# A change to a kernel

A Trainium2 kernel in raw Bass. Each change is traced through the code before it is run; then its result is given, and at the end why.

## The inputs

From the reference program:

~~~python
D_MODEL = 1024
BATCH = 1
SEQ = 512
DEPTH = 2
HEAD_DIM = 64
A_HEADS = 8
A_KV_HEADS = 2
B_HEADS = 8
B_KV_HEADS = 2
IDX_HEADS = 8
IDX_DIM = 64
WINDOW = 128
BLOCK = 128
TOPK_MAX = 256
ROPE_THETA = 10000.0
D_FF = ((-(-8 * D_MODEL // 3)) + 255) // 256 * 256
ALPHA = (2.0 * DEPTH) ** 0.25
BETA = (8.0 * DEPTH) ** -0.25
A_Q = A_HEADS * HEAD_DIM
A_KV = A_KV_HEADS * HEAD_DIM
B_Q = B_HEADS * HEAD_DIM
B_KV = B_KV_HEADS * HEAD_DIM
I_Q = IDX_HEADS * IDX_DIM
I_K = IDX_DIM
I_W = IDX_HEADS
_PIECES = [A_Q, A_KV, A_KV, B_Q, B_KV, B_KV, I_Q, I_K]
SPLITS = [int(v) for v in np.cumsum(_PIECES)]
D_IN = SPLITS[-1] + I_W
kernel_name = "hybrid_swa_sink_dsa_deepnorm_adaln"
_drawn_inputs = setup_inputs
def setup_inputs(seed: int = 0) -> dict:
    key = jax.random.key(seed)
    ks = jax.random.split(key, 20)
    f32 = jnp.float32
    nrm = lambda k, shape, s: jax.random.normal(k, shape, f32) * s
    x = nrm(ks[0], (BATCH, SEQ, D_MODEL), 1.0)
    c = nrm(ks[1], (BATCH, D_MODEL), 1.0)
    offset = jax.random.randint(ks[2], (BATCH, 1), 0, 1024, dtype=jnp.int32)
    positions = offset + jnp.arange(SEQ, dtype=jnp.int32)[None, :]
    w_ada = nrm(ks[3], (DEPTH, D_MODEL, 6 * D_MODEL), 0.5 * D_MODEL ** -0.5)
    b_ada = nrm(ks[4], (DEPTH, 6 * D_MODEL), 0.01)
    col_scale = np.ones((D_IN,), np.float32)
    col_scale[SPLITS[1]:SPLITS[2]] = BETA
    col_scale[SPLITS[4]:SPLITS[5]] = BETA
    w_in = nrm(ks[5], (DEPTH, D_MODEL, D_IN), D_MODEL ** -0.5) * jnp.asarray(col_scale)
    attn_sinks = nrm(ks[6], (DEPTH, A_HEADS), 1.0)
    g_a = 1.0 + nrm(ks[7], (DEPTH, A_Q), 0.02)
    g_b = 1.0 + nrm(ks[8], (DEPTH, B_Q), 0.02)
    w_o = nrm(ks[9], (DEPTH, A_Q + B_Q, D_MODEL), BETA * (A_Q + B_Q) ** -0.5)
    ln1_g = 1.0 + nrm(ks[10], (DEPTH, D_MODEL), 0.02)
    ln1_b = nrm(ks[11], (DEPTH, D_MODEL), 0.02)
    w_gate = nrm(ks[12], (DEPTH, D_MODEL, D_FF), D_MODEL ** -0.5)
    w_up = nrm(ks[13], (DEPTH, D_MODEL, D_FF), D_MODEL ** -0.5)
    w_down = nrm(ks[14], (DEPTH, D_FF, D_MODEL), BETA * D_FF ** -0.5)
    ln2_g = 1.0 + nrm(ks[15], (DEPTH, D_MODEL), 0.02)
    ln2_b = nrm(ks[16], (DEPTH, D_MODEL), 0.02)
    return {"x": x, "c": c, "positions": positions, "w_ada": w_ada, "b_ada": b_ada,
            "w_in": w_in, "attn_sinks": attn_sinks, "g_a": g_a, "g_b": g_b, "w_o": w_o,
            "ln1_g": ln1_g, "ln1_b": ln1_b, "w_gate": w_gate, "w_up": w_up, "w_down": w_down,
            "ln2_g": ln2_g, "ln2_b": ln2_b}
def setup_inputs(seed=0):
    import zlib
    import numpy as np
    out = dict(_drawn_inputs(seed))
    spreads = {}
    factors = {'attn_sinks': 4.013, 'g_a': 6.032, 'g_b': 5.72}
    for name, (base, spread) in spreads.items():
        noise = np.random.default_rng([zlib.crc32(name.encode()), seed]).standard_normal(out[name].shape)
        drawn = base * np.exp(spread * noise) if base else spread * noise
        out[name] = __import__('jax').numpy.asarray(drawn.astype(out[name].dtype))
    for name, factor in factors.items():
        out[name] = (out[name] * factor).astype(out[name].dtype)
    return out
~~~

## The kernel

This version passes the check below. Parts that the changes do not touch are left out, as marked.

~~~python
from contextlib import ExitStack
import numpy as np
import concourse.bass as bass
from concourse import mybir
F32 = mybir.dt.float32
F32R = mybir.dt.float32r
I32 = mybir.dt.int32
ALU = mybir.AluOpType
ACT = mybir.ActivationFunctionType
P = 128
D_MODEL, SEQ, DEPTH = 1024, 512, 2
HD = 64
HEADS = 8
# ... lines 14 to 20 left out
T = SEQ // P
KD = D_MODEL // P
HALF = D_MODEL // 2
FC = D_FF // P
FG = (12, FC - 12)
PW = 1024
CW = (512, 328, 512, 256, 512)
CK = (2, 2, 2, 4, 2)
CP = tuple(KD // k for k in CK)
C0P = tuple(sum(CP[:c]) for c in range(5))
WO_P = sum(CP)
GU_P = (WO_P + 8, WO_P + 8 + 2 * FG[0] + FG[0])
DN_P = (GU_P[0] + 2 * FG[0], GU_P[1] + 2 * FG[1])
NP = DN_P[1] + FG[1]
RING = 4
assert NP % RING == 0 and NP == 92 and D_MODEL == 1024 and SEQ == 512
PHASES = [(C0P[c], CP[c]) for c in range(5)] + [(WO_P, 4), (WO_P + 4, 4)]
# ... lines 38 to 43 left out
IDX_TILES = (3, 2, 1)
WO0_ORDER = (0, 3, 1, 2)
SC_AT = (None, 0, 256, 640)
SC_W = 1152
# ... lines 48 to 70 left out
ROUND_TILES = {i: [t for t in IDX_TILES if i in ROUNDS_AT[t]] for i in range(64)}
MASKS_AT = {36: (1,), 41: (3,), 54: (2,)}
SH1, SC1, SH2, SC2, GT1, GT2 = range(6)
# ... lines 74 to 83 stand in the diff
CUT = -3.1e38
NEG = -1.0e38
def keys_of(unit):
# ... lines 87 to 89 left out
def build_trunk(nc, x, c_col, positions, inv_freq, weights, w_ada, b_ada, b_gate, ln_col, ln_row, sinks, g_col, out):
    with ExitStack() as ctx:
        def sb(name, shape, dt=F32, on=ctx):
            return on.enter_context(nc.sbuf_tensor(name, shape, dt))
        def sem(name):
            return ctx.enter_context(nc.semaphore(name))
        bank = [ctx.enter_context(nc.psum_tensor(f"bank{i}", [P, 512], F32)) for i in range(8)]
        w_raw = sb("w_raw", [P, RING, PW])
        w_hi = sb("w_hi", [P, RING, PW], F32R)
        w_lo = sb("w_lo", [P, RING, PW], F32R)
        xs = sb("xs", [P, T, D_MODEL])
        hT_hi = sb("hT_hi", [P, KD, SEQ], F32R)
        hT_lo = sb("hT_lo", [P, KD, SEQ], F32R)
        scratch = sb("scratch", [P, PW])
        ada_w = sb("ada_w", [P, RING, PW])
        ada_acc = sb("ada_acc", [P, 2, PW])
# ... lines 106 to 108 left out
        ident = sb("ident", [P, P])
# ... lines 110 to 113 left out
        cc = sb("cc", [P, 2, KD])
        modb = sb("modb", [P, 6 * DEPTH, KD])
        mod = sb("mod", [P, 6 * DEPTH, KD])
        lnc = sb("lnc", [P, 2 * DEPTH, 2, KD])
        hcoef = sb("hcoef", [P, 2 * DEPTH, 2, KD])
        gcol = sb("gcol", [P, DEPTH, 2, 4])
        nsink = sb("nsink", [P, DEPTH, HEADS])
# ... lines 121 to 133 left out
        with ExitStack() as att:
# ... lines 135 to 142 left out
            scores = sb("scores", [P, SC_W], on=att)
# ... lines 144 to 146 left out
        angles = pq[:, 1, 0:2]
        queries = qT[:].rearrange("p a b s -> p (a b s)")
        keys = kT[:].rearrange("p a b s -> p (a b s)")
        first_ada = [ada_w[:, n, :] for n in range(RING)]
# ... lines 151 to 154 left out
        first_ada += [pk[:].rearrange("p t n -> p (t n)"), g_row[:]]
        with ExitStack() as ffn:
            gu_hi = sb("gu_hi", [P, FG[0], SEQ], F32R, on=ffn)
            gu_lo = sb("gu_lo", [P, FG[0], SEQ], F32R, on=ffn)
            silu_g = sb("silu_g", [P, 2, SEQ], on=ffn)
            gu = sb("gu", [P, 2, SEQ], on=ffn)
# ... lines 161 to 167 stand in the diff
        pos_in = sem("pos_in")
        row_in = sem("row_in")
        c_in = sem("c_in")
# ... lines 171 to 174 left out
        hi_ready = sem("hi_ready")
        lo_ready = sem("lo_ready")
        piece_used = sem("piece_used")
# ... lines 178 to 180 left out
        h_scaled_dve = sem("h_scaled_dve")
        h_scaled_act = sem("h_scaled_act")
        h_hi = sem("h_hi")
        h_lo = sem("h_lo")
# ... lines 185 to 222 left out
        gu_lo_ready = sem("gu_lo_ready")
        ada_used = sem("ada_used")
        ada_half = sem("ada_half")
# ... lines 226 to 231 stand in the diff
        late_coef = sem("late_coef")
        late_transposed = sem("late_transposed")
        late_scaled_dve = sem("late_scaled_dve")
        late_scaled_act = sem("late_scaled_act")
        late_hi = sem("late_hi")
        late_lo = sem("late_lo")
# ... lines 238 to 242 left out
        rope_angle = sem("rope_angle")
        rope_table = sem("rope_table")
        def mod_column(g, k, n):
# ... lines 246 to 253 stand in the diff
            return g % 2 if g < 5 else int(g not in (9, 11))
        def converted(l, p):
            return l * NP + p + 1
# ... lines 257 to 266 left out
        def wait_phase(eng, l, q, t):
            if place(q, t) < T - 1:
                eng.wait_ge(tile_done, l * 33 + 3 * q + place(q, t) + 1)
            else:
                eng.wait_ge(piece_used, used(l, PHASES[q][0] + PHASES[q][1] - 1))
        def dve_chunks(stage, t):
            return 0 if stage > 0 and t < 2 else 4
        def scaled_dve(stage, t):
            return t + 1 if stage == 0 else T + 2 * (stage - 1) + max(t - 1, 0)
        def h_part(stage, t):
            return gt_row if stage == 0 and t % 2 else scratch
# ... lines 278 to 282 left out
        def at_tile(stage, t):
            return T * stage + t + 1
# ... lines 285 to 339 left out
        def _(sp):
            for n in range(2 * KD):
                sp.dma_start(first_ada[n][:, 0:EARLY], w_ada[n // KD, n % KD][:, 0:EARLY])\
                    .then_inc(ada_first_in[n], 16)
            def load_x(t):
# ... lines 345 to 360 stand in the diff
                    sp.wait_ge(lo_ready, i * RING + (s - RING + 1))
                    sp.dma_start(w_raw[:, s, :], weights[i * RING + s]).then_inc(raw_in[s], 16)
            for t in range(T):
                for half in range(2):
                    sp.wait_ge(out_ready, 2 * t + half + 1)
                    cols = slice(half * HALF, (half + 1) * HALF)
                    sp.dma_start(out[t][:, cols], xs[:, t, cols]).then_inc(out_done, 16)
            sp.wait_ge(out_done, 16 * 2 * T)
        @block.gpsimd
        def _(pool):
            fetched = [2 * KD]
            def ada_fetch(upto):
                while fetched[0] < upto:
# ... lines 374 to 377 left out
                    pool.dma_start(ada_w[:, n % RING, :], w_ada[n // KD, n % KD]).then_inc(ada_in[n % RING], 16)
# ... lines 379 to 423 left out
            def ln_rows(stage):
                if stage > 1:
                    pool.wait_ge(affine_done, at_tile(stage - 2, T - 1))
# ... lines 427 to 429 left out
            nc.gpsimd.memset(ident[:], 0.0).then_inc(pool_step, 1)
# ... lines 431 to 439 left out
            summed = 0
            for part, cols in enumerate((slice(0, EARLY), LATE)):
# ... lines 442 to 448 stand in the diff
                                                first_ada[n if i else first][:, cols], ALU.add)\
                            .then_inc(ada_summed, 1)
# ... lines 451 to 507 left out
        def _(pe):
# ... lines 509 to 516 left out
            def transpose_x(stage, t, b0):
# ... lines 518 to 520 left out
                else:
                    pe.wait_ge(xhat_ready, at_tile(stage - 1, t))
                if t >= 2:
                    pe.wait_ge(h_scaled_dve, scaled_dve(stage, t - 2))
                    pe.wait_ge(h_scaled_act, at_tile(stage, t - 2))
# ... lines 526 to 529 left out
            def reduce_mod(g, b):
                pe.wait_ge(ada_used, (g + 1) * KD)
                for k in range(KD):
                    m = pe.matmul(bank[b][:, k:k + 1], ada_acc[:, g % 2, k * P:(k + 1) * P], ones[:, 0:1],
                                  start=True, stop=True)
# ... lines 535 to 559 stand in the diff
                                          start=not vector and g == 0 and k == KE, stop=vector,
                                          skip_group_check=True)
                        if vector:
                            m.then_inc(mod_reduced, 1)
            def early_transpose(t):
                pe.wait_ge(x_in[t], 16)
                pe.wait_ge(consts, 4)
                if t == 1:
                    pe.wait_ge(early_taken, 2)
                if t >= 2:
# ... lines 570 to 584 stand in the diff
                    pe.matmul(bank[7][:, 0:2 * P], ident[:], band[:], start=True, stop=True)
            def spread_gate(l, which, b):
                g = ADA_ORDER.index((l, (GT1, GT2)[which]))
                pe.wait_ge(ada_used, (g + 1) * KD)
                for half in range(2):
                    m = pe.matmul(bank[b + half][:], ones[:], ada_acc[:, acc_of(g), half * 512:(half + 1) * 512],
                                  start=True, stop=True)
                m.then_inc(gt_spread, 1)
            def fresh_piece(dst, l, p, a_hi, a_lo, rows, k0, nk, width, first, last):
                s = slot(l, p)
                pe.wait_ge(hi_ready, converted(l, p))
# ... lines 596 to 599 left out
                pe.wait_ge(lo_ready, converted(l, p))
# ... lines 601 to 605 left out
            def accumulate(l, q, j0, j1, a_hi, a_lo, nk, width, wait_tile, wait_rows=None):
                p0, n = PHASES[q]
# ... lines 608 to 628 left out
            def finish_tile(l, q, t, a_hi, a_lo, wait_tile):
                p0, n = PHASES[q]
# ... lines 631 to 648 left out
            def project_first(l):
                p0, n = PHASES[0]
                def block(t, j):
# ... lines 652 to 665 left out
                    if t == T - 1:
                        m.then_inc(piece_used, 1)
# ... lines 668 to 675 left out
            def open_first():
                p0, n = PHASES[0]
                def product(t, k, a, w, first=False, last=False):
                    at = (k % CK[0]) * CW[0]
                    return pe.matmul(bank[BANKS[0] + t][:], a[:, k, t * P:(t + 1) * P],
                                     w[:, slot(0, p0 + k // CK[0]), at:at + CW[0]], start=first, stop=last)
                def pairs(t, j, a, w):
# ... lines 683 to 740 stand in the diff
                    else:
                        if l == 0:
# ... lines 743 to 745 left out
                accumulate(l, c, j0, j1, hT_hi, hT_lo, CK[c], CW[c], wait_tile)
            def finish_queries(l, t):
                p0, n = PHASES[2]
                rows = slice(t * P, (t + 1) * P)
                for j in range(2, n):
                    if t == 0:
                        wait_piece(l, p0 + j)
# ... lines 753 to 758 left out
                    if t == T - 1:
                        m.then_inc(piece_used, 1)
# ... lines 761 to 906 left out
            def out_first(l, t):
                p0, n = PHASES[WO0]
# ... lines 909 to 951 left out
            def gate_up(l, g):
# ... lines 953 to 982 left out
                def product(j, cols):
                    s = (s0 + j) % RING
                    for k in range(KD):
                        w = slice(k * P, (k + 1) * P)
                        m = split_product(bank[b0 + j][:, cols], w_hi[:, s, w], w_lo[:, s, w],
                                          hT_hi[:, k, cols], hT_lo[:, k, cols], k == 0, k == KD - 1)
                    return m
# ... lines 990 to 1013 left out
            def down(l, g, half):
                q = DN00 + 2 * g + half
                last = (g, half) == (1, 1)
# ... lines 1017 to 1019 left out
                def wait_tile(t):
# ... lines 1021 to 1024 left out
                    elif q == DN00 and t == T - 1:
                        pe.wait_ge(mod_taken, ADA_COLUMNS)
# ... lines 1027 to 1041 left out
                for t in range(T):
                    finish_tile(l, q, t, gu_hi, gu_lo, wait_tile)
                    if l + 1 < DEPTH and t > 0:
# ... lines 1045 to 1057 stand in the diff
                if l == 0:
                    open_first()
                else:
# ... lines 1061 to 1113 left out
        def _(act):
            conv = [0]
            def convert(l, upto):
                while conv[0] < min(l * NP + upto, DEPTH * NP):
                    p = conv[0]
                    if WO_P <= p % NP < WO_P + 8:
                        act.wait_ge(weight_gained, 8 * l + p % NP - WO_P + 1)
                    else:
                        act.wait_ge(raw_in[p % RING], 16 * (p // RING + 1))
                    act.wait_ge(piece_used, p + 1)
                    nc.scalar.activation(w_hi[:, p % RING, :], w_raw[:, p % RING, :], ACT.Copy).then_inc(hi_ready, 1)
                    conv[0] += 1
            def build_h(stage, t, b0, upto):
# ... lines 1127 to 1134 left out
                for k in range(dve_chunks(stage, t), KD):
                    m = nc.scalar.activation(h_part(stage, t)[:, k * P:(k + 1) * P],
                                             bank[b0 + 2 * (t % 2) + k // 4][:, (k % 4) * P:(k % 4 + 1) * P],
                                             ACT.Identity, scale=hcoef[:, stage, 0, k:k + 1],
                                             bias=hcoef[:, stage, 1, k:k + 1])
# ... lines 1140 to 1146 left out
            def evacuate(l, c, t):
# ... lines 1148 to 1155 left out
                elif c == 1:
# ... lines 1157 to 1163 left out
                    nc.scalar.activation(wi[:, t, :], src[:, HD + 2 * P:HD + 2 * P + HEADS], ACT.Copy,
                                         scale=HEADS ** -0.5 * HD ** -0.5).then_inc(proj_evac, 1)
# ... lines 1166 to 1185 left out
            def relu(l, i, h):
                act.wait_ge(idx_scored, 24 * l + 8 * i + h + 1)
                part = index_bank(h)[:, 0:(IDX_TILES[i] + 1) * P]
# ... lines 1189 to 1242 left out
            def feed(l, g):
                p0 = GU_P[g]
                f0 = gu_before(l, g)
                s0 = slot(l, p0)
                with act.Fori(0, FG[g] // 2) as i:
                    for f in range(2):
                        act.wait_ge(piece_used, i * 4 + used(l, p0 + 2 * f))
                        nc.scalar.activation(silu_g[:, f, :], bank[GU_BANK[g] + 2 * f][:], ACT.Silu)\
                            .then_inc(gate_read, 1)
                        for j in (2 * f + 4, 2 * f + 5):
                            s = (s0 + j) % RING
                            act.wait_ge(raw_in[s], i * 16 + 16 * ((l * NP + p0 + j) // RING + 1))
                            act.wait_ge(piece_used, i * 4 + (l * NP + p0 + j + 1))
                            nc.scalar.activation(w_hi[:, s, :], w_raw[:, s, :], ACT.Copy).then_inc(hi_ready, 1)
                        act.wait_ge(gu_ready, i * 2 + (f0 + f + 1 + 2))
                        nc.scalar.activation(gu_hi[:, bass.ds(i * 2 + f, 1), :], gu[:, f:f + 1, :], ACT.Copy)\
                            .then_inc(gu_hi_ready, 1)
                conv[0] += 4 * (FG[g] // 2)
            def build_early(t, upto):
# ... lines 1262 to 1270 stand in the diff
                act.wait_ge(h_scaled_act, at_tile(0, t))
                act.wait_ge(h_scaled_dve, scaled_dve(0, t))
                nc.scalar.activation(hT_hi[:, 0:KE, t * P:(t + 1) * P],
# ... lines 1274 to 1293 stand in the diff
            act.dma_start(angles[:, 0, 32:36].bitcast(I32), positions).then_inc(pos_in, 16)
            for dst, src in ((modb[:], b_ada), (lnc[:], ln_col), (gcol[:], g_col)):
                act.dma_start(dst, src).then_inc(small_in, 16)
            act.dma_start(nsink[:], sinks.to_broadcast([P, DEPTH, HEADS])).then_inc(small_in, 16)
            act.wait_ge(c_in, 16)
            nc.scalar.activation(cc[:, 1, :], cc[:, 0, :], ACT.Silu).then_inc(rope_table, 1)
            nc.scalar.sem_inc(gate_read, 2)
            act.wait_ge(rope_table, 1)
            for n in SUM_FIRST[0] + SUM_FIRST[1]:
# ... lines 1303 to 1320 stand in the diff
                        convert(l, C0P[2] + 2)
                    for t in range(T):
# ... lines 1323 to 1372 left out
        def _(dve):
# ... lines 1374 to 1376 left out
            def step(ins):
                steps[0] += 1
                ins.then_inc(dve_step, 1)
                dve.wait_ge(dve_step, steps[0])
            def convert(l, upto):
                while conv[0] < min(l * NP + upto, DEPTH * NP):
                    p = conv[0]
                    dve.wait_ge(hi_ready, p + 1)
                    if WO_P + 4 <= p % NP < WO_P + 8:
                        dve.wait_ge(weight_gained, 8 * l + p % NP - WO_P + 1)
                        dve.wait_ge(lo_ready, p)
                    nc.vector.tensor_tensor(w_lo[:, p % RING, :], w_raw[:, p % RING, :],
                                            w_hi[:, p % RING, :].bitcast(F32), ALU.subtract).then_inc(lo_ready, 1)
                    conv[0] += 1
# ... lines 1391 to 1394 left out
                        dve.wait_ge(ada_used, n)
                    ada_piece(n, k, g)
# ... lines 1397 to 1433 stand in the diff
                    .then_inc(early_taken, 1)
                dve.wait_ge(early_taken, 2)
# ... lines 1436 to 1444 stand in the diff
                                               in1=lnc[:, 0, 0, ks], op0=ALU.add, op1=ALU.mult)
                step(nc.vector.scalar_tensor_tensor(out=hcoef[:, 0, 1, ks], in0=mod[:, 1, ks], scalar=1.0,
                                                    in1=lnc[:, 0, 1, ks], op0=ALU.add, op1=ALU.mult))
                nc.vector.tensor_tensor(hcoef[:, 0, 1, ks], hcoef[:, 0, 1, ks], mod[:, 0, ks], ALU.add)\
                    .then_inc(ready, 1)
                dve.wait_ge(ready, 1)
# ... lines 1451 to 1457 stand in the diff
                m.then_inc(h_scaled_dve, 1)
            def split_early(t):
                dve.wait_ge(h_hi, at_tile(0, t))
                cols = slice(t * P, (t + 1) * P)
# ... lines 1462 to 1477 stand in the diff
                if k == 0:
                    if g == 11:
# ... lines 1480 to 1484 left out
                else:
                    nc.vector.scalar_tensor_tensor(out=acc, in0=ada_w[:, n % RING, :], scalar=cc[:, 1, k:k + 1],
                                                   in1=acc, op0=ALU.mult, op1=ALU.add).then_inc(ada_used, 1)
            def take_mod(g, b):
# ... lines 1489 to 1496 left out
                m.then_inc(mod_taken, 1)
# ... lines 1498 to 1548 left out
            def add_index_head(l, i, h):
# ... lines 1550 to 1553 left out
                part = index_bank(h)[:, 0:w]
# ... lines 1555 to 1714 left out
            def affine(stage, t):
                dve.wait_ge(row_in, 32 * stage)
                dve.wait_ge(x_transposed, at_tile(stage, t))
                step(nc.vector.tensor_tensor(xs[:, t, :], xs[:, t, :], g_row[:], ALU.mult))
                nc.vector.tensor_tensor(xs[:, t, :], xs[:, t, :], b_row[:], ALU.add).then_inc(affine_done, 1)
                dve.wait_ge(affine_done, at_tile(stage - 1, t))
            def rope_tables():
                two_pi = 2.0 * np.pi
                c1 = np.float32(np.round(two_pi * 2 ** 8) / 2 ** 8)
                c2 = np.float32(np.round((two_pi - float(c1)) * 2 ** 20) / 2 ** 20)
                c3 = np.float32(two_pi - float(c1) - float(c2))
                magic = 1.5 * 2 ** 23
                pos_f = top8[:, 0, 0:T]
                step(nc.vector.tensor_copy(pos_f, angles[:, 0, 32:36].bitcast(I32)))
                ang = angles[:, 0, 64:192]
                for t in range(T):
# ... lines 1731 to 1737 stand in the diff
                step(nc.vector.tensor_scalar(turns, turns, -magic, None, ALU.add))
                r = angles[:, 1, 0:256]
                for i in range(2):
                    m = nc.vector.scalar_tensor_tensor(out=r[:, i * 128:(i + 1) * 128],
                                                       in0=turns[:, i * 128:(i + 1) * 128], scalar=-float(c1),
                                                       in1=ang, op0=ALU.mult, op1=ALU.add)
# ... lines 1744 to 1750 stand in the diff
                step(nc.vector.tensor_scalar(r[:, 128:256], r[:, 128:256], float(np.float32(np.pi / 2)), None,
                                             ALU.add))
                pi = float(np.nextafter(np.float32(np.pi), np.float32(0)))
                nc.vector.tensor_scalar(r, r, pi, -pi, ALU.min, ALU.max).then_inc(rope_angle, 1)
            def rope_signs():
                dve.wait_ge(rope_table, 2)
                s = angles[:, 1, 0:128].rearrange("p (t d) -> p t d", t=T)
                c = angles[:, 1, 128:256].rearrange("p (t d) -> p t d", t=T)
                nc.vector.tensor_scalar(sin_t[:, :, 0:32], s, -1.0, None, ALU.mult)
                nc.vector.tensor_copy(sin_t[:, :, 32:64], s)
                nc.vector.tensor_copy(cos_t[:, :, 0:32], c)
                nc.vector.tensor_copy(cos_t[:, :, 32:64], c).then_inc(tables_ready, 1)
                dve.wait_ge(tables_ready, 1)
# ... lines 1764 to 1794 left out
            def feed(l, g):
                p0 = GU_P[g]
# ... lines 1797 to 1816 left out
                for i0, i1 in ((0, 1), (1, 5), (5, 6)) if with_ada else ((0, FG[g] // 2),):
                    with dve.Fori(i0, i1) as i:
                        for f in range(2):
# ... lines 1820 to 1824 left out
                            nc.vector.tensor_tensor(gu[:, f, :], bank[GU_BANK[g] + 2 * f + 1][:], silu_g[:, f, :],
                                                    ALU.mult).then_inc(gu_ready, 1)
                            low_half(i, 2 * f + 5)
                            dve.wait_ge(gu_hi_ready, i * 2 + (f0 + f + 1))
                            at = bass.ds(i * 2 + f, 1)
# ... lines 1830 to 1833 left out
                        if with_ada and i1 == 5:
                            dve.wait_ge(mod_reduced, i + 4)
                            nc.vector.tensor_tensor(mod[:, bass.ds(i + 4, 1), :],
                                                    bank[3][:, 0:KD].unsqueeze(1),
                                                    modb[:, bass.ds(i + 4, 1), :], ALU.add).then_inc(mod_taken, 1)
                if with_ada:
                    dve.wait_ge(mod_taken, ADA_COLUMNS)
                conv[0] += 4 * (FG[g] // 2)
            nc.vector.sem_inc(gu_ready, 2)
            dve.wait_ge(consts, 4)
# ... lines 1844 to 1851 stand in the diff
            first_coefficients(0, KE, coef_ready)
# ... lines 1853 to 1878 stand in the diff
                    convert(l, C0P[1] + 2)
                    for t in range(2, T):
                        rope_direct(t)
                    convert(l, C0P[1] + 3)
# ... lines 1883 to 1964 left out
    for half in range(2):
        cols = slice(half * HALF, (half + 1) * HALF)
# ... lines 1967 to 2001 left out
    before = np.concatenate([np.stack([one, zero])[None], rows[:-1]])
# ... lines 2003 to 2026 left out
~~~

## The check

Each version is built for the chip and then run in the instruction-level simulator with its race detector on. The run must end, and the outputs must be finite and agree with the reference within bounds. A version can fail by a data race, a semaphore race, a deadlock, NaN or inf, wrong values, a read of memory that it has not written, or a refusal by the build. The simulator fills memory that was never written with NaN and refuses most reads of bytes that still belong to an earlier tile.

## Change 1, to the kernel above

~~~diff
--- before.py
+++ after.py
@@ -74,10 +74,11 @@
 ADA_ORDER = ((0, SH1), (0, SC1), (0, SH2), (0, GT1), (0, SC2), (1, SH1), (1, SC1), (1, SH2), (1, SC2),
              (0, GT2), (1, GT1), (1, GT2))
 ADA_COLUMNS = 8
-SUM_FIRST = ((1, 3, 5, 7), (8, 9, 10, 11))
-VECTOR_FIRST = ((0, 2, 4, 6), (12, 13, 14, 15))
+SUM_FIRST = ((1, 3, 6), (8, 9, 11))
+VECTOR_FIRST = ((0, 2, 4, 5, 7), (10, 12, 13, 14, 15))
 MOD_WIDE = (P, 64)
-KE = 6
+KE = 4
+KH = KE // 2
 EARLY = KE * P
 LATE = slice(EARLY, D_MODEL)
 TAKEN = -3.3e38
@@ -161,7 +162,7 @@
             ztmp = sb("ztmp", [P, HALF], on=ffn)
         raw_in = [sem(f"raw_in{i}") for i in range(RING)]
         ada_first_in = [sem(f"ada_first_in{i}") for i in range(2 * KD)]
-        ada_late_in = [sem(f"ada_late_in{i}") for i in range(2)]
+        ada_late_in = [sem(f"ada_late_in{i}") for i in range(2 * KD)]
         ada_in = [sem(f"ada_in{i}") for i in range(RING)]
         x_in = [sem(f"x_in{i}") for i in range(T)]
         small_in = sem("small_in")
@@ -226,6 +227,7 @@
         ada_scaled = sem("ada_scaled")
         ada_summed = sem("ada_summed")
         mod_taken = sem("mod_taken")
+        late_taken = sem("late_taken")
         early_reduced = sem("early_reduced")
         early_taken = sem("early_taken")
         late_sum = sem("late_sum")
@@ -246,8 +248,10 @@
             b, at = (2 + k // 4, (k % 4) * P) if g == 0 else (6, k * 64)
             return bank[b][:, at:at + n]
         def late_column(g, k, n):
-            at = (2 * g + k - KE) * 64
+            at = (KE * g + k - KE) * 64
             return bank[4][:, at:at + n]
+        def late_bank(k):
+            return bank[KE + (k + 1 - KE) % 4]
         def columns_to(g):
             return sum(v not in (GT1, GT2) for _, v in ADA_ORDER[:g + 1])
         def acc_of(g):
@@ -345,16 +349,15 @@
                 sp.dma_start(xs[:, t, :], x[t]).then_inc(x_in[t], 16)
             def load_w(s):
                 sp.dma_start(w_raw[:, s, :], weights[s]).then_inc(raw_in[s], 16)
+            load_w(0)
             load_x(0)
-            load_w(0)
             load_w(1)
             load_x(1)
-            load_w(2)
             load_x(2)
             load_x(3)
             for n in range(2 * KD):
-                sp.dma_start(first_ada[n][:, LATE], w_ada[n // KD, n % KD][:, LATE])\
-                    .then_inc(ada_late_in[n // KD], 16)
+                sp.dma_start(first_ada[n][:, LATE], w_ada[n // KD, n % KD][:, LATE]).then_inc(ada_late_in[n], 16)
+            load_w(2)
             load_w(3)
             with sp.Fori(1, DEPTH * NP // RING) as i:
                 for s in range(RING):
@@ -442,7 +445,7 @@
                 for g in range(2):
                     first, total = SUM_FIRST[g][:2]
                     for i, n in enumerate(SUM_FIRST[g][1:]):
-                        pool.wait_ge(ada_scaled, 8 * part + 4 * g + i + 2)
+                        pool.wait_ge(ada_scaled, 6 * part + 3 * g + i + 2)
                         if i > 0:
                             pool.wait_ge(ada_summed, summed)
                         nc.gpsimd.tensor_tensor(first_ada[total][:, cols], first_ada[total][:, cols],
@@ -535,25 +538,23 @@
                 m.then_inc(mod_reduced, 1)
             def first_mod(g, vector, first):
                 if not vector:
-                    pe.wait_ge(ada_summed, 3 * (g + 1))
+                    pe.wait_ge(ada_summed, 2 * (g + 1))
                 part = ada_acc[:, g, :] if vector else first_ada[SUM_FIRST[g][1]]
                 for k in range(KE):
-                    if vector and k % 4 == 0:
-                        pe.wait_ge(ada_half, 8 * (g + 1) - 1 + k // 4)
+                    if vector and k == 0:
+                        pe.wait_ge(ada_half, 5 * (g + 1))
                     m = pe.matmul(mod_column(g, k, MOD_WIDE[g]), part[:, k * P:(k + 1) * P],
                                   ones[:, 0:MOD_WIDE[g]], start=first and k % (512 // MOD_WIDE[g]) == 0,
                                   stop=not first, skip_group_check=True)
                 if not first:
                     m.then_inc(early_reduced, 1)
             def late_mod():
-                pe.wait_ge(h_scaled_dve, scaled_dve(0, 2))
-                pe.wait_ge(h_scaled_act, at_tile(0, 2))
                 for vector in (False, True):
                     for g in range(2):
                         if vector:
-                            pe.wait_ge(late_sum, 4 * (g + 1))
+                            pe.wait_ge(late_sum, 5 * (g + 1))
                         else:
-                            pe.wait_ge(ada_summed, 6 + 3 * (g + 1))
+                            pe.wait_ge(ada_summed, 4 + 2 * (g + 1))
                         part = ada_acc[:, g, :] if vector else first_ada[SUM_FIRST[g][1]]
                         for k in range(KE, KD):
                             m = pe.matmul(late_column(g, k, 64), part[:, k * P:(k + 1) * P], ones[:, 0:64],
@@ -570,15 +571,12 @@
                     pe.wait_ge(h_scaled_dve, scaled_dve(0, t - 2))
                     pe.wait_ge(h_scaled_act, at_tile(0, t - 2))
                 for k in range(KE):
-                    m = pe.transpose(bank[4 + 2 * (t % 2) + k // 3][:, (k % 3) * P:(k % 3 + 1) * P],
+                    m = pe.transpose(bank[4 + 2 * (t % 2) + k // KH][:, (k % KH) * P:(k % KH + 1) * P],
                                      xs[:, t, k * P:(k + 1) * P], ident[:])
                 m.then_inc(x_transposed, 1)
-            def late_transpose():
-                pe.wait_ge(h_scaled_dve, scaled_dve(0, T - 1))
-                pe.wait_ge(h_scaled_act, at_tile(0, T - 1))
-                for k in range(KE, KD):
-                    for t in range(T):
-                        m = pe.transpose(bank[k][:, t * P:(t + 1) * P], xs[:, t, k * P:(k + 1) * P], ident[:])
+            def late_transpose(k):
+                for t in range(T):
+                    m = pe.transpose(late_bank(k)[:, t * P:(t + 1) * P], xs[:, t, k * P:(k + 1) * P], ident[:])
                 m.then_inc(late_transposed, 1)
             def keep_clock(count):
                 for n in range(count):
@@ -683,58 +681,67 @@
                     for k in range(CK[0] * j, CK[0] * (j + 1)):
                         m = product(t, k, a, w, k == 0 and a is hT_hi and w is w_hi)
                     return m
+                early = range(KE // CK[0])
                 pe.wait_ge(h_hi, at_tile(0, 0))
-                for j in range(2):
-                    pe.wait_ge(hi_ready, converted(0, p0 + j))
-                    pairs(0, j, hT_hi, w_hi)
+                pe.wait_ge(hi_ready, converted(0, p0))
+                pairs(0, 0, hT_hi, w_hi)
                 early_transpose(1)
                 pe.wait_ge(lo_ready, converted(0, p0))
                 pairs(0, 0, hT_hi, w_lo)
                 pe.wait_ge(h_lo, at_tile(0, 0))
-                for j in range(2):
-                    pairs(0, j, hT_lo, w_hi)
+                pairs(0, 0, hT_lo, w_hi)
+                pe.wait_ge(hi_ready, converted(0, p0 + 1))
+                pairs(0, 1, hT_hi, w_hi)
+                pairs(0, 1, hT_lo, w_hi)
+                early_transpose(2)
                 pe.wait_ge(lo_ready, converted(0, p0 + 1))
                 pairs(0, 1, hT_hi, w_lo)
-                pe.wait_ge(hi_ready, converted(0, p0 + 2))
-                pairs(0, 2, hT_hi, w_hi)
-                pairs(0, 2, hT_lo, w_hi)
-                early_transpose(2)
-                pe.wait_ge(lo_ready, converted(0, p0 + 2))
-                pairs(0, 2, hT_hi, w_lo)
                 for t in range(1, T):
                     pe.wait_ge(h_hi, at_tile(0, t))
-                    for j in range(n - 1):
+                    for j in early:
                         pairs(t, j, hT_hi, w_hi)
                     if t == 1:
                         early_transpose(T - 1)
                     pe.wait_ge(h_lo, at_tile(0, t))
-                    for j in range(n - 1):
+                    for j in early:
                         pairs(t, j, hT_lo, w_hi)
                         m = pairs(t, j, hT_hi, w_lo)
                         if t == T - 1:
                             m.then_inc(piece_used, 1)
-                    if t == T - 2:
-                        late_mod()
-                        late_transpose()
+                pe.wait_ge(h_scaled_dve, scaled_dve(0, T - 1))
+                pe.wait_ge(h_scaled_act, at_tile(0, T - 1))
+                for k in range(KE, KD - 1):
+                    late_transpose(k)
+                late_mod()
+                pe.wait_ge(late_taken, 2)
+                late_transpose(KD - 1)
+                j = KE // CK[0]
                 pe.wait_ge(late_hi, 1)
-                pe.wait_ge(hi_ready, converted(0, p0 + n - 1))
-                for t in range(T):
-                    for k in range(KE, KD):
-                        product(t, k, hT_hi, w_hi)
-                    if t == 0:
-                        pe.wait_ge(lo_ready, converted(0, p0 + n - 1))
-                    for k in range(KE, KD):
-                        product(t, k, hT_hi, w_lo)
-                    if t == 0:
-                        pe.wait_ge(late_lo, 1)
-                    for k in range(KE, KD):
-                        m = product(t, k, hT_lo, w_hi, last=k == KD - 1)
+                pe.wait_ge(hi_ready, converted(0, p0 + j))
+                for t in range(T):
+                    pairs(t, j, hT_hi, w_hi)
+                pe.wait_ge(late_lo, 1)
+                for t in range(T):
+                    pairs(t, j, hT_lo, w_hi)
+                pe.wait_ge(lo_ready, converted(0, p0 + j))
+                for t in range(T):
+                    m = pairs(t, j, hT_hi, w_lo)
+                m.then_inc(piece_used, 1)
+                pe.wait_ge(late_hi, 2)
+                pe.wait_ge(hi_ready, converted(0, p0 + j + 1))
+                pe.wait_ge(late_lo, 2)
+                pe.wait_ge(lo_ready, converted(0, p0 + j + 1))
+                for t in range(T):
+                    pairs(t, j + 1, hT_hi, w_hi)
+                    pairs(t, j + 1, hT_lo, w_hi)
+                    for k in range(KD - CK[0], KD):
+                        m = product(t, k, hT_hi, w_lo, last=k == KD - 1)
                     m.then_inc(tile_done if t < T - 1 else piece_used, 1)
             def project(l, c, j0, j1):
                 def wait_tile(t):
                     if c == 1 and l == 0:
-                        pe.wait_ge(late_scaled_dve, 1)
-                        pe.wait_ge(late_scaled_act, 1)
+                        pe.wait_ge(late_scaled_dve, 2)
+                        pe.wait_ge(late_scaled_act, 2)
                     elif c == 1:
                         pe.wait_ge(h_scaled_dve, scaled_dve(2 * l, T - 1))
                         pe.wait_ge(h_scaled_act, at_tile(2 * l, T - 1))
@@ -1045,13 +1052,13 @@
                         transpose_x(2 * l + 2, t - 1, 4)
             pe.wait_ge(consts, 4)
             pe.wait_ge(ada_scaled, 2)
-            keep_clock(11)
+            keep_clock(4)
             first_mod(0, True, True)
             first_mod(0, False, False)
             keep_clock(6)
             first_mod(1, False, True)
+            keep_clock(2)
             first_mod(1, True, False)
-            pe.wait_ge(rope_table, 2)
             early_transpose(0)
             keep_clock(3)
             for l in range(DEPTH):
@@ -1262,9 +1269,9 @@
                 act.wait_ge(coef_ready, 1)
                 act.wait_ge(x_transposed, at_tile(0, t))
                 parts_free(act, 0, t)
-                for k in range(3, KE):
+                for k in range(KH, KE):
                     m = nc.scalar.activation(h_part(0, t)[:, k * P:(k + 1) * P],
-                                             bank[4 + 2 * (t % 2) + 1][:, (k - 3) * P:(k - 2) * P],
+                                             bank[4 + 2 * (t % 2) + 1][:, (k - KH) * P:(k - KH + 1) * P],
                                              ACT.Identity, scale=hcoef[:, 0, 0, k:k + 1], bias=hcoef[:, 0, 1, k:k + 1])
                 m.then_inc(h_scaled_act, 1)
                 convert(0, upto)
@@ -1274,20 +1281,22 @@
                                      h_part(0, t)[:, 0:EARLY].rearrange("p (k s) -> p k s", k=KE), ACT.Copy)\
                     .then_inc(h_hi, 1)
             def scale_late(g):
-                act.wait_ge(ada_late_in[g], 16 * KD)
                 for n in SUM_FIRST[g]:
+                    act.wait_ge(ada_late_in[n], 16)
                     nc.scalar.activation(first_ada[n][:, LATE], first_ada[n][:, LATE], ACT.Copy,
                                          scale=cc[:, 1, n % KD:n % KD + 1]).then_inc(ada_scaled, 1)
-            def build_late():
+            def build_late(i):
+                k = KE + 2 * i
+                part = h_part(0, i)
                 act.wait_ge(late_coef, 1)
-                act.wait_ge(late_transposed, 1)
-                act.wait_ge(h_lo, at_tile(0, 2))
-                act.wait_ge(h_hi, at_tile(0, 2))
-                nc.scalar.activation(scratch[:, 0:512], bank[KE][:], ACT.Identity, scale=hcoef[:, 0, 0, KE:KE + 1],
-                                     bias=hcoef[:, 0, 1, KE:KE + 1]).then_inc(late_scaled_act, 1)
-                act.wait_ge(late_scaled_act, 1)
-                act.wait_ge(late_scaled_dve, 1)
-                nc.scalar.activation(hT_hi[:, KE:KD, :], scratch[:].rearrange("p (k s) -> p k s", k=2), ACT.Copy)\
+                act.wait_ge(late_transposed, 2 * i + 1)
+                act.wait_ge(h_lo, at_tile(0, 2 + i))
+                act.wait_ge(h_hi, at_tile(0, 2 + i))
+                nc.scalar.activation(part[:, 0:512], late_bank(k)[:], ACT.Identity, scale=hcoef[:, 0, 0, k:k + 1],
+                                     bias=hcoef[:, 0, 1, k:k + 1]).then_inc(late_scaled_act, 1)
+                act.wait_ge(late_scaled_act, i + 1)
+                act.wait_ge(late_scaled_dve, i + 1)
+                nc.scalar.activation(hT_hi[:, k:k + 2, :], part[:].rearrange("p (k s) -> p k s", k=2), ACT.Copy)\
                     .then_inc(late_hi, 1)
             act.dma_start(cc[:, 0, :], c_col).then_inc(c_in, 16)
             act.dma_start(angles[:, 0, 0:32], inv_freq.to_broadcast([P, 32])).then_inc(pos_in, 16)
@@ -1303,18 +1312,19 @@
                 act.wait_ge(ada_first_in[n], 16)
                 nc.scalar.activation(first_ada[n][:, 0:EARLY], first_ada[n][:, 0:EARLY], ACT.Copy,
                                      scale=cc[:, 1, n % KD:n % KD + 1]).then_inc(ada_scaled, 1)
-            act.wait_ge(rope_angle, 1)
-            nc.scalar.activation(angles[:, 1, 0:256], bank[5][:, 0:2 * P], ACT.Sin).then_inc(rope_table, 1)
             convert(0, 1)
             build_early(0, 1)
             convert(0, 2)
-            build_early(1, 3)
-            build_early(2, 3)
+            for t in range(1, T):
+                build_early(t, 2)
             scale_late(0)
-            build_early(T - 1, 3)
             scale_late(1)
-            convert(0, 4)
-            build_late()
+            convert(0, 3)
+            build_late(0)
+            build_late(1)
+            convert(0, C0P[1] + 2)
+            act.wait_ge(rope_angle, 1)
+            nc.scalar.activation(angles[:, 1, 0:256], scores[:, 2 * P:4 * P], ACT.Sin).then_inc(rope_table, 1)
             for l in range(DEPTH):
                 for c in range(2):
                     if c == 1:
@@ -1397,37 +1407,31 @@
             def first_vector(g):
                 for i, n in enumerate(VECTOR_FIRST[g]):
                     dve.wait_ge(ada_first_in[n], 16)
-                    for half in range(2):
-                        cols = slice(half * HALF, min((half + 1) * HALF, EARLY))
-                        part = bank[half][:, 0:cols.stop - cols.start]
-                        done = 8 * g + 2 * i + half
-                        out = ada_acc[:, g, cols] if n == VECTOR_FIRST[g][-1] else part
-                        c = cc[:, 1, n % KD:n % KD + 1]
-                        if i == 0:
-                            if g > 0:
-                                dve.wait_ge(ada_half, 8)
-                            m = nc.vector.tensor_scalar(out, first_ada[n][:, cols], c, None, ALU.mult)
-                        else:
-                            dve.wait_ge(ada_half, done - 1)
-                            m = nc.vector.scalar_tensor_tensor(out=out, in0=first_ada[n][:, cols], scalar=c,
-                                                               in1=part, op0=ALU.mult, op1=ALU.add)
-                        m.then_inc(ada_half, 1)
+                    part = bank[0][:]
+                    out = ada_acc[:, g, 0:EARLY] if n == VECTOR_FIRST[g][-1] else part
+                    c = cc[:, 1, n % KD:n % KD + 1]
+                    dve.wait_ge(ada_half, 5 * g + i)
+                    if i == 0:
+                        m = nc.vector.tensor_scalar(out, first_ada[n][:, 0:EARLY], c, None, ALU.mult)
+                    else:
+                        m = nc.vector.scalar_tensor_tensor(out=out, in0=first_ada[n][:, 0:EARLY], scalar=c,
+                                                           in1=part, op0=ALU.mult, op1=ALU.add)
+                    m.then_inc(ada_half, 1)
             def late_vector(g):
-                dve.wait_ge(ada_late_in[g], 16 * KD)
                 acc = ada_acc[:, g, LATE]
                 for i, n in enumerate(VECTOR_FIRST[g]):
                     c = cc[:, 1, n % KD:n % KD + 1]
+                    dve.wait_ge(ada_late_in[n], 16)
                     if i == 0:
                         m = nc.vector.tensor_scalar(acc, first_ada[n][:, LATE], c, None, ALU.mult)
                     else:
-                        dve.wait_ge(late_sum, 4 * g + i)
+                        dve.wait_ge(late_sum, 5 * g + i)
                         m = nc.vector.scalar_tensor_tensor(out=acc, in0=first_ada[n][:, LATE], scalar=c, in1=acc,
                                                            op0=ALU.mult, op1=ALU.add)
                     m.then_inc(late_sum, 1)
             def take_early():
                 dve.wait_ge(early_reduced, 1)
-                nc.vector.tensor_tensor(mod[:, 0, 0:4], bank[2][:, 0:4 * P:P], modb[:, 0, 0:4], ALU.add)
-                nc.vector.tensor_tensor(mod[:, 0, 4:KE], bank[3][:, 0:(KE - 4) * P:P], modb[:, 0, 4:KE], ALU.add)\
+                nc.vector.tensor_tensor(mod[:, 0, 0:KE], bank[2][:, 0:KE * P:P], modb[:, 0, 0:KE], ALU.add)\
                     .then_inc(early_taken, 1)
                 dve.wait_ge(early_reduced, 2)
                 nc.vector.tensor_tensor(mod[:, 1, 0:KE], bank[6][:, 0:64 * KE:64], modb[:, 1, 0:KE], ALU.add)\
@@ -1436,9 +1440,10 @@
             def take_late():
                 dve.wait_ge(mod_reduced, 2)
                 for g in range(2):
-                    nc.vector.tensor_tensor(mod[:, g, KE:KD], bank[4][:, 128 * g:128 * (g + 1):64], modb[:, g, KE:KD],
-                                            ALU.add).then_inc(mod_taken, 1)
-                dve.wait_ge(mod_taken, 2)
+                    nc.vector.tensor_tensor(mod[:, g, KE:KD], bank[4][:, 256 * g:256 * (g + 1):64], modb[:, g, KE:KD],
+                                            ALU.add).then_inc(late_taken, 1)
+                dve.wait_ge(late_taken, 2)
+                nc.vector.sem_inc(mod_taken, 2)
             def first_coefficients(k0, k1, ready):
                 ks = slice(k0, k1)
                 nc.vector.scalar_tensor_tensor(out=hcoef[:, 0, 0, ks], in0=mod[:, 1, ks], scalar=1.0,
@@ -1451,7 +1456,7 @@
             def scale_early(t):
                 dve.wait_ge(x_transposed, at_tile(0, t))
                 parts_free(dve, 0, t)
-                for k in range(3):
+                for k in range(KH):
                     m = nc.vector.tensor_scalar(h_part(0, t)[:, k * P:(k + 1) * P],
                                                 bank[4 + 2 * (t % 2)][:, k * P:(k + 1) * P],
                                                 hcoef[:, 0, 0, k:k + 1], hcoef[:, 0, 1, k:k + 1], ALU.mult, ALU.add)
@@ -1462,16 +1467,20 @@
                 nc.vector.tensor_tensor(hT_lo[:, 0:KE, cols],
                                         h_part(0, t)[:, 0:EARLY].rearrange("p (k s) -> p k s", k=KE),
                                         hT_hi[:, 0:KE, cols].bitcast(F32), ALU.subtract).then_inc(h_lo, 1)
-            def build_late():
-                dve.wait_ge(late_transposed, 1)
-                dve.wait_ge(h_hi, at_tile(0, 2))
-                dve.wait_ge(h_lo, at_tile(0, 2))
-                k = KE + 1
-                nc.vector.tensor_scalar(scratch[:, 512:1024], bank[k][:], hcoef[:, 0, 0, k:k + 1],
+            def scale_late(i):
+                k = KE + 2 * i + 1
+                dve.wait_ge(late_transposed, 2 * i + 2)
+                dve.wait_ge(h_hi, at_tile(0, 2 + i))
+                dve.wait_ge(h_lo, at_tile(0, 2 + i))
+                nc.vector.tensor_scalar(h_part(0, i)[:, 512:1024], late_bank(k)[:], hcoef[:, 0, 0, k:k + 1],
                                         hcoef[:, 0, 1, k:k + 1], ALU.mult, ALU.add).then_inc(late_scaled_dve, 1)
-                dve.wait_ge(late_hi, 1)
-                nc.vector.tensor_tensor(hT_lo[:, KE:KD, :], scratch[:].rearrange("p (k s) -> p k s", k=2),
-                                        hT_hi[:, KE:KD, :].bitcast(F32), ALU.subtract).then_inc(late_lo, 1)
+            def split_late(i):
+                k = KE + 2 * i
+                dve.wait_ge(late_scaled_act, i + 1)
+                dve.wait_ge(late_scaled_dve, i + 1)
+                dve.wait_ge(late_hi, i + 1)
+                nc.vector.tensor_tensor(hT_lo[:, k:k + 2, :], h_part(0, i)[:].rearrange("p (k s) -> p k s", k=2),
+                                        hT_hi[:, k:k + 2, :].bitcast(F32), ALU.subtract).then_inc(late_lo, 1)
             def ada_piece(n, k, g):
                 dve.wait_ge(ada_in[n % RING], 16 * ((n - 2 * KD) // RING + 1))
                 acc = ada_acc[:, acc_of(g), :]
@@ -1731,7 +1740,7 @@
                     m = nc.vector.tensor_scalar(ang[:, t * 32:(t + 1) * 32], angles[:, 0, 0:32],
                                                 pos_f[:, t:t + 1], None, ALU.mult)
                 step(m)
-                turns = bank[4][:, P:3 * P]
+                turns = scores[:, 0:2 * P]
                 nc.vector.tensor_scalar(turns[:, 0:128], ang, 1.0 / two_pi, None, ALU.mult)
                 step(nc.vector.tensor_scalar(turns[:, 128:256], ang, 1.0 / two_pi, 0.25, ALU.mult, ALU.add))
                 step(nc.vector.tensor_scalar(turns, turns, magic, None, ALU.add))
@@ -1744,7 +1753,7 @@
                 step(m)
                 step(nc.vector.scalar_tensor_tensor(out=r, in0=turns, scalar=-float(c2), in1=r,
                                                     op0=ALU.mult, op1=ALU.add))
-                reduced = bank[5][:, 0:2 * P]
+                reduced = scores[:, 2 * P:4 * P]
                 step(nc.vector.scalar_tensor_tensor(out=reduced, in0=turns, scalar=-float(c3), in1=r,
                                                     op0=ALU.mult, op1=ALU.add))
                 r = reduced
@@ -1844,8 +1853,6 @@
             nc.vector.sem_inc(ada_used, 2 * KD)
             dve.wait_ge(rope_table, 1)
             first_vector(0)
-            dve.wait_ge(pos_in, 16 * 2)
-            rope_tables()
             first_vector(1)
             dve.wait_ge(small_in, 16 * 4)
             take_early()
@@ -1853,26 +1860,30 @@
             scale_early(0)
             convert(0, 1)
             split_early(0)
+            scale_early(1)
             convert(0, 2)
-            scale_early(1)
-            convert(0, 3)
             split_early(1)
             scale_early(2)
-            late_vector(0)
             split_early(2)
             scale_early(T - 1)
+            split_early(T - 1)
+            late_vector(0)
             late_vector(1)
-            split_early(T - 1)
-            convert(0, 4)
-            rope_signs()
-            step(nc.vector.tensor_scalar(nsink[:], nsink[:], -1.0, None, ALU.mult))
             take_late()
             first_coefficients(KE, KD, late_coef)
-            build_late()
+            scale_late(0)
+            scale_late(1)
+            split_late(0)
+            convert(0, 3)
+            split_late(1)
+            convert(0, C0P[1] + 1)
+            dve.wait_ge(pos_in, 16 * 2)
+            rope_tables()
+            step(nc.vector.tensor_scalar(nsink[:], nsink[:], -1.0, None, ALU.mult))
+            rope_signs()
             for l in range(DEPTH):
                 convert(l, 4)
                 if l == 0:
-                    convert(l, C0P[1] + 1)
                     for t in range(2):
                         rope_direct(t)
                     ada_group(2, 0, 2)
~~~

### Trace

1. The hunks, in order.
- `SUM_FIRST` becomes 3+3 and `VECTOR_FIRST` 5+5. `KE` goes 6 to 4, `KH` is 2, `EARLY` is 512.
- `ada_late_in` grows to 16 semaphores and `late_taken` is new.
- `late_column` gets four 64-column slots per g in bank 4. `late_bank(k)` is new.
- SP reorders its loads, with `load_w(2)` after the late ada loads.
- Pool waits on `6 * part + 3 * g + i + 2`.
- PE: `first_mod`, `late_mod`, `early_transpose`, `late_transpose(k)`, `open_first`, `wait_tile` and the opening sequence change; `rope_table` 2 is no longer awaited.
- ACT: `build_early` split, `scale_late`, `build_late(i)`, and Sin from `scores` late.
- DVE: `first_vector` in bank 0, `late_vector`, `take_early`, `take_late`, `scale_late`, `split_late`; rope scratch moves to `scores`, and rope runs after the late half.

2. Do the lists cover 0..15? Group 0 is {1,3,6} with {0,2,4,5,7}; group 1 is {8,9,11} with {10,12,13,14,15}. Each index occurs once. Every `ada_late_in[n]` therefore has one DMA, and one engine awaits it at 16.

3. Pool sums. For g=0, i=0 adds `first_ada[1]` into `first_ada[3]` at `ada_scaled` 2; i=1 adds 6 at 3. For g=1 the waits are 5 and 6; part 1 has 8, 9, 11, 12. ACT gives 6 per part in the same list order. `ada_summed` reaches 2, 4, 6, 8. PE waits for `2 * (g + 1)` = 2, 4 and `4 + 2 * (g + 1)` = 6, 8, which match.

4. `first_vector`. g=0 waits `ada_half` 0..4 and g=1 waits 5..9, so each op sees its predecessor complete. Bank 0 holds 512 fp32, exactly `EARLY`, and of the inputs only `in1` is PSUM. The last op writes `ada_acc[:, g, 0:EARLY]`; PE waits for 5 or 10. Reuse of bank 0 by g=1 waits for 5, after the last read. If phase 0 opens bank 0, it does so after `h_hi` 1, which follows `coef_ready` and so all of this.

5. Early mod columns. g=0 occupies bank 2 at 0,128,256,384, with start at k=0 only. g=1 occupies bank 6 at 0,64,128,192, with start at k=0. In both, the second `first_mod` accumulates. `bank[2][:, 0:KE * P:P]` and `bank[6][:, 0:64 * KE:64]` give four columns each. `keep_clock` writes bank 7 on PE, so the new calls clear no bits of bank 6.

6. PE no longer waits for `rope_table` 2 before `early_transpose(0)`. Is anything left in banks 4 and 5? `turns` and `reduced` are now in `scores`, so the removed wait had guarded only bank use that is gone. Tile 0 takes banks 4,5 and tile 1 banks 6,7; bank 6 is guarded by `early_taken` 2. Tiles 2 and 3 wait for both scalers of t-2.

7. The early chain for deadlock. PE needs `h_hi` 1 and `hi_ready` 1, then transposes tile 1. DVE: `scale_early(0)`, `convert(0, 1)`, `split_early(0)`, `scale_early(1)`; the last needs only tile 1's transpose. Tile 2's transpose needs `lo_ready` 1, `h_lo` 1 and `hi_ready` 2, all earlier on DVE or ACT. Tile 3's needs `lo_ready` 2 and `h_hi` 2; DVE's `convert(0, 2)` and ACT's `build_early(1, 2)` come before anything that waits for tile 3. `split_early(T - 1)` precedes `late_vector`, so `h_lo` 4 arrives. No cycle closes. The body of `parts_free` is left out; the printed order still puts split t-2 before scale t on DVE.

8. Late transposes. `late_bank`: k=4→5, 5→6, 6→7, 7→4. PE first waits for `scaled_dve(0, T - 1)` = 4 and `at_tile(0, T - 1)` = 4, so all of banks 4..7 have been read. `late_mod` then uses bank 4 alone: g=0 at 0..255, g=1 at 256..511, start at g=0, k=4 only. By the Trainium skill's PSUM page that clears the bank's bits once, and the other columns overwrite first and add second. `take_late` reads the strides `256 * g` with four columns. k=7 enters bank 4 after `late_taken` 2, hence after both reads.

9. Counts: `late_transposed` is 1..4 for k=4..7. ACT i=0 waits for 1 and reads bank 5; DVE i=0 waits for 2 (bank 6); ACT i=1 for 3 (bank 7); DVE i=1 for 4 (bank 4). `late_sum` reaches 5 and 10, matching `5 * (g + 1)`.

10. Staging. `h_part(0, 0)` is scratch and `h_part(0, 1)` is `gt_row`. Both engines wait for `h_lo` and `h_hi` at 3 and 4, the last uses of each. ACT copies after both `late_scaled` values reach i+1; DVE splits after `late_hi` i+1. Could DVE stall in `scale_late(1)` while PE needs `late_lo`? PE issues k=7 after `late_taken`, before it awaits `late_hi`, so no.

11. Products. Tile 0, pieces 0 and 1: hi·hi, hi·lo and lo·hi once each. Tiles 1..3: the `early` loop gives the same three, and start falls on k=0 of the first. Piece 2 is j=2 with k=4,5 and all three passes for four tiles; piece 3 is k=6,7 likewise. `piece_used` gains 2, 1 and 1, and `tile_done` gains 3, as before in total. Phase 1 waits for `late_scaled` 2 on both sides, which covers all four banks.

12. Conversion. ACT's `convert(0, C0P[1] + 2)` means pieces up to 5. Piece 4 needs `piece_used` 5 and `raw_in[0]` 32; SP reloads slot 0 at `lo_ready` 1. Piece 5 needs `piece_used` 6 and `lo_ready` 2. The initial increment is in a left-out line, but the formula with base RING requires only pieces 0 and 1, released in the early loop. None of it waits for rope. DVE converts through piece 4 before `rope_tables`, and ACT's Sin wait follows, so `rope_angle` is reachable. SP's later `load_w(2)` waits for nothing.

13. `scores` as rope scratch. The list `first_ada` has left-out entries, and `scores` may be one. DVE reaches `rope_tables` after `mod_reduced` 2, which follows PE's last read of the sums and so Pool's, ACT's and DVE's. DVE writes both halves before Sin, and `step` closes each dependent pair. `rope_signs` waits for `rope_table` 2. Two widths of 256 fit 1152.

14. `angles` lives in `pq[:, 1, 0:2]` and is now read after phase 0 can finish. Could an ACT evacuation overwrite `angles` before `rope_signs`? ACT issues evacuations after Sin, and `rope_signs` on DVE comes after Sin too. The destination of the c=0 branch is in left-out lines; no printed line shows a write to index 1. This stays open as a risk.

15. `take_late` adds 2 to `mod_taken` by `sem_inc` after waiting for `late_taken` 2, so the sequencer increment cannot run ahead of the reads. Reuse of `ada_acc` by later `ada_piece` calls follows `mod_reduced` 2. `nsink` is negated after `small_in` 64. Fourteen plus one more semaphores is small growth.

16. Weighing: no printed wait, count or column disagrees. The riskiest new access is PE's k=7 transpose into bank 4, closed by `pe.wait_ge(late_taken, 2)`. The residual risk is the moved rope phase against unseen uses of `pq`. The forecast is a pass.

Verdict before the run: it passes the check (chance of passing: 81 in 100).

### Result

The version passed the check. It also gave the right result on a Trainium2 chip.

## Why change 1 passed

A near version failed with a semaphore race:

~~~text
SemaphoreRace: SP (I-74) increments semaphore 104:ada_first_in0 from 16 to 32 and is not ordered after DVE (I-8220)'s wait for it >= 16, which can be met by SP (I-52) (incremented it to 16) and also by this update: on hardware the wait may pass after either.
~~~

From that version to this one:

~~~diff
--- before.py
+++ after.py
@@ -163,4 +163,5 @@
         raw_in = [sem(f"raw_in{i}") for i in range(RING)]
         ada_first_in = [sem(f"ada_first_in{i}") for i in range(2 * KD)]
+        ada_late_in = [sem(f"ada_late_in{i}") for i in range(2 * KD)]
         ada_in = [sem(f"ada_in{i}") for i in range(RING)]
         x_in = [sem(f"x_in{i}") for i in range(T)]
@@ -356,5 +357,5 @@
             load_x(3)
             for n in range(2 * KD):
-                sp.dma_start(first_ada[n][:, LATE], w_ada[n // KD, n % KD][:, LATE]).then_inc(ada_first_in[n], 16)
+                sp.dma_start(first_ada[n][:, LATE], w_ada[n // KD, n % KD][:, LATE]).then_inc(ada_late_in[n], 16)
             load_w(2)
             load_w(3)
@@ -1282,5 +1283,5 @@
             def scale_late(g):
                 for n in SUM_FIRST[g]:
-                    act.wait_ge(ada_first_in[n], 32)
+                    act.wait_ge(ada_late_in[n], 16)
                     nc.scalar.activation(first_ada[n][:, LATE], first_ada[n][:, LATE], ACT.Copy,
                                          scale=cc[:, 1, n % KD:n % KD + 1]).then_inc(ada_scaled, 1)
@@ -1421,5 +1422,5 @@
                 for i, n in enumerate(VECTOR_FIRST[g]):
                     c = cc[:, 1, n % KD:n % KD + 1]
-                    dve.wait_ge(ada_first_in[n], 32)
+                    dve.wait_ge(ada_late_in[n], 16)
                     if i == 0:
                         m = nc.vector.tensor_scalar(acc, first_ada[n][:, LATE], c, None, ALU.mult)
~~~

The rule comes from the DMA page and the message: a wait is sound only if no other increment that is ordered neither after the wait nor after the increments it counts can help to meet it. SP issues the 16 early loads, each of columns `0:EARLY`, then the x loads and the loads of W pieces 0 and 1, then the 16 `LATE` loads, and in the printed lines it waits on nothing that shows an early load has landed or been consumed. The late load of a row can therefore be in flight with the early one.

This version gives each late load its own `ada_late_in[n]`. `ada_first_in[n]` and `ada_late_in[n]` then each receive one increment of 16, and every consumer waits for 16.

The near version put both loads on `ada_first_in[n]`. Its late consumers waited for 32, but `first_vector` still waited for 16. The message names exactly that: SP (I-74) takes `ada_first_in0` from 16 to 32 without being ordered after DVE (I-8220)'s wait for 16. Row 0 is in `VECTOR_FIRST[0]`.

The DMA page says that the increment is made of +1 writes by engines that finish independently, and that two DMAs sharing a semaphore can fill each other's count. The first product could then read early columns that had not landed. That outcome on a chip for the near version is not run.

The kernel before the change also kept the late loads apart, on `ada_late_in[n // KD]`, awaited only at `16 * KD`.

The trace in hindsight. The forecast was right. Step 2 decided the point that the near version exposes: "Every `ada_late_in[n]` therefore has one DMA, and one engine awaits it at 16." It did not say that the late load can be in flight while a consumer still waits for the early one, so the danger itself went unnamed.

Step 14 left `pq` index 1 open because the evacuation lines are left out; the pass settles that doubt for the checker, and the correct chip run shows no wrong value from it. Step 4 rested on a guess about phase 0's bank, step 7 on the left-out body of `parts_free`, and step 12 on a left-out initial increment of `piece_used`.

To carry over. When a load is split into an early and a late DMA with nothing ordering the late one after the early one's completion or its consumer's wait, check that no wait for the first count can be met by increments of the second; here that took a separate semaphore for the late part.
